# A change to a kernel

A Trainium2 kernel in raw Bass. Each change is traced through the code before it is run; then its result is given, and at the end why.

## The inputs

From the reference program:

~~~python
D_MODEL = 1024
BATCH = 1
SEQ = 256
DEPTH = 2
DEC_BATCH = 8
DEC_SEQ = 4
PAST_LEN = 2048
PAGE_SIZE = 128
N_EVEN = (DEPTH + 1) // 2
N_ODD = DEPTH // 2
H_A = 4
DK_A = D_MODEL // 16
DV_A = D_MODEL // 8
GK_RANK = 16
GATE_NORM = 16.0
GLA_CHUNK = 16
POOL_WINDOWS = (2, 4, 8, 16)
POOL_CH = D_MODEL // 2
POOL_GROUP = POOL_CH // len(POOL_WINDOWS)
POOL_BUF = max(POOL_WINDOWS) - 1
IN_A = 2 * H_A * DK_A + 2 * H_A * DV_A + GK_RANK + POOL_CH
MIX_A = H_A * DV_A + POOL_CH
H_C = 4
DK_C = D_MODEL // H_C
DV_C = 2 * DK_C
RET_CHUNK = 64
IN_C = 2 * H_C * DK_C + 2 * H_C * DV_C
MIX_C = H_C * DV_C
N_EXPERTS = 64
N_GROUPS = 8
TOPK_GROUPS = 4
TOP_K = 8
D_EXPERT = D_MODEL // 4
D_SHARED = D_MODEL // 4
ROUTED_SCALE = 2.5
P_DIM = 256
ALPHA = (2.0 * DEPTH) ** 0.25
BETA = (8.0 * DEPTH) ** -0.25
NORM_EPS = 1e-5
kernel_name = 'gla_pool_retnet_moe_deepnorm_step'
F32 = jnp.float32
~~~

The reference program's inputs, by name, type and shape:

~~~text
x_prompt: float32 [1, 256, 1024]
x_sample: float32 [8, 4, 1024]
state_gla: float32 [1, 8, 4, 64, 128]
state_pool: float32 [1, 8, 15, 512]
state_ret: float32 [1, 8, 4, 256, 512]
p_prompt: float32 [2, 1, 256, 256]
p_sample: float32 [2, 8, 4, 256]
w_in_a: float32 [1, 1024, 2064]
w_gk2: float32 [1, 16, 256]
b_gk: float32 [1, 256]
g_norm_a: float32 [1, 128]
w_pool: float32 [1, 4, 128, 128]
b_pool: float32 [1, 4, 128]
pool_scale: float32 [1, 512]
w_out_a: float32 [1, 1024, 1024]
w_in_c: float32 [1, 1024, 6144]
w_out_c: float32 [1, 2048, 1024]
ln1_g: float32 [2, 1024]
ln1_b: float32 [2, 1024]
ln2_g: float32 [2, 1024]
ln2_b: float32 [2, 1024]
w_router: float32 [2, 1024, 64]
router_bias: float32 [2, 64]
w_exp_gate: float32 [2, 64, 1024, 256]
w_exp_up: float32 [2, 64, 1024, 256]
w_exp_down: float32 [2, 64, 256, 1024]
w_sh_gate: float32 [2, 1024, 256]
w_sh_up: float32 [2, 1024, 256]
w_sh_down: float32 [2, 256, 1024]
w_ple_gate: float32 [2, 1024, 1024]
w_ple_proj: float32 [2, 256, 1024]
~~~

## The kernel

This version passes the check below. Parts that the changes do not touch are left out, as marked.

~~~python
from contextlib import ExitStack
import numpy as np
import concourse.bass as bass
# ... lines 4 to 9 stand in the diff
ACT = mybir.ActivationFunctionType
AX = mybir.AxisListType
P = 128
D = 1024
SEQ = 256
NSEQ = 8
DSEQ = 4
PAST = 2048
TS = NSEQ * DSEQ
T = SEQ + TS
CH = [(0, 128), (128, 128), (256, TS)]
# ... lines 21 to 23 left out
H = 4
# ... lines 25 to 33 left out
E = 64
# ... lines 35 to 37 left out
DE = 256
ROUTED = 2.5
PD = 256
ALPHA = (2.0 * DEPTH) ** 0.25
# ... lines 42 to 51 stand in the diff
def uses(bank, pr, n):
    if not isinstance(pr, int):
        return (2, 3, 2)[bank] * pr + n
    short = max(pr - (PAIRS - 2), 0)
    return (2, 3, 2)[bank] * pr + n - (0, short, 0)[bank]
# ... lines 57 to 60 left out
    def take(self, n):
        a = self.ap[:, self.at:self.at + n]
        self.at += n
        assert self.at <= self.size, (self.at, self.size)
        return a
def constants():
# ... lines 67 to 73 stand in the diff
    first = np.where(t < SEQ, t % CA == 0, t % DSEQ == 0)
    causal = (p[:, None] // CA == p[None, :] // CA) & (p[:, None] <= p[None, :])
    s = np.arange(TS)
    causal_s = np.zeros((P, TS), bool)
    causal_s[:TS] = (s[:, None] // DSEQ == s[None, :] // DSEQ) & (s[:, None] <= s[None, :])
    inv = np.stack([1.0 / np.minimum(np.arange(16) + 1, w) for w in WINDOWS])
    even = [np.tile(1.0 - first, (P, 1)), causal * 1.0, causal_s * 1.0,
            (p[:, None] // CA == np.arange(8)[None, :]) * 1.0,
            ((p[:, None] // DSEQ) == np.arange(8)[None, :]) * 1.0,
            np.tile(inv.reshape(-1), (P, 1))]
# ... lines 84 to 93 left out
    ds = np.zeros((P, H, TS))
# ... lines 95 to 237 left out
def trunk(nc, A, O, C):
    GRP = plan_groups()
    PANELS = plan_panels()
    NUM, n = {}, 0
    for name, _ in PANELS:
        NUM[name] = n
        n += MOE_PANELS if name[0].startswith("moe") else 1
    LAST = {}
# ... lines 246 to 252 stand in the diff
    with ExitStack() as ctx:
        def sb(name, cols, dt=F32):
            return ctx.enter_context(nc.sbuf_tensor(name, [P, cols], dt))
        names = {}
        def sem(*name):
            key = "_".join(map(str, name))
            if key not in names:
                names[key] = ctx.enter_context(nc.semaphore(key))
            return names[key]
        W = sb("weights", SLOTS * PW)
        Xb = sb("x_tok", 3 * D)
        XTb = sb("x_feat", KC * T)
        LNb = sb("ln_rows", 2 * D)
        CC = sb("const", C[0].shape[1])
        SIDE = sb("side", 2048)
        SMb = sb("small", 480)
# ... lines 269 to 276 stand in the diff
        XT = XTb[:, :].rearrange("p (c t) -> p c t", c=KC)
        LN = LNb[:, :].rearrange("p (k n) -> p k n", k=2)
# ... lines 279 to 285 stand in the diff
        sm = Cut(SMb[:, :], 480)
        ones = sm.take(P)
        onesA = sm.take(P)
        onesC = sm.take(P)
        eps, zero1 = sm.take(1), sm.take(1)
        rbias = sm.take(E)
# ... lines 292 to 294 left out
        colmax, flagf = sm.take(1), sm.take(1)
# ... lines 296 to 318 left out
        DD = LXB.rearrange("p (g t) -> p g t", g=4)
# ... lines 320 to 361 left out
        LASTU = a.take(PW)
        LASTD0 = a.take(2048)
        HSf = a.take(2 * T).rearrange("p (f t) -> p f t", f=2)
        PT = a.take(2 * T).rearrange("p (f t) -> p f t", f=2)
        SC, MSK = (a.take(3 * E).rearrange("p (j e) -> p j e", j=3) for _ in range(2))
        LASTD = LASTD0, AR[:, a.at:a.at + 2048]
        SEL, MK, MR, CUM = (a.take(3 * E).rearrange("p (j e) -> p j e", j=3) for _ in range(4))
        PIN = a.take(3 * PD).rearrange("p (j n) -> p j n", j=3)
        WR = a.take(KC * E)
        assert a.at >= PW + 4096 + 2 * T * 2 + 2 * 3 * E
        G8 = a.take(24 * 8).rearrange("p (g k) -> p g k", g=24)
        GS, RK = a.take(24), a.take(24)
        GT8, GE8 = (a.take(192) for _ in range(2))
# ... lines 375 to 390 stand in the diff
        def halves_of(panel):
            return panel[:, 0:2048], panel[:, 2048:4096]
        def wp(num):
            s = num % SLOTS
            return W[:, s * PW:(s + 1) * PW]
        bank_full = [sem("bank_full", b) for b in range(8)]
        bank_free = [sem("bank_emptied", b) for b in range(8)]
        slot_full = [sem("panel_landed", s) for s in range(SLOTS)]
        phase_end = sem("phase_end")
        def bank(name):
            return PS[:, GRP[name][0], :]
# ... lines 402 to 410 left out
        def full(eng, name):
            b, u = GRP[name]
            eng.wait_ge(bank_full[b], u + 1)
        def emptied(eng, name):
            b, u = GRP[name]
            eng.wait_ge(bank_free[b], u + 1)
        def landed(eng, name):
            n = NUM[name]
            eng.wait_ge(slot_full[n % SLOTS], 32 * (n // SLOTS + 1))
        class Steps:
# ... lines 421 to 427 left out
            def run(self, ins):
                ins.then_inc(self.sem, 1)
                self.n += 1
                self.last = (self.sem, self.n)
            def free(self, ins, name):
                b, u = GRP[name]
                ins.then_inc(bank_free[b], 1)
# ... lines 435 to 463 left out
        def tokens(eng, dst, src, s):
            pr, sa = src
            eng.dma_start(dst[:, 0:2, :], pr.rearrange("(j p) n -> p j n", p=P)).then_inc(s, 16)
            eng.dma_start(dst[0:TS, 2, :], sa).then_inc(s, 16)
# ... lines 468 to 471 left out
        def norm_rows(eng, l, k):
            for i, nm in enumerate((f"ln{k}_g", f"ln{k}_b")):
                eng.dma_start(norm_place(l, k)[i], A[nm][l:l + 1, :].broadcast_to([P, D])).then_inc(sem("ln_in", l, k), 16)
        @block.sync
        def _(sp):
            def wait_slot(num):
                if num >= SLOTS:
                    g = LAST[num - SLOTS]
                    if g[0].startswith("moe"):
                        sp.wait_ge(bank_full[g[1]], GRP[(g[0],)][g[1]] + g[2])
                    else:
                        full(sp, g)
            def panel(name, parts):
                num = NUM[name]
                wait_slot(num)
                for dst, src in parts(wp(num)):
                    sp.dma_start(dst, src).then_inc(slot_full[num % SLOTS], 16)
# ... lines 489 to 503 left out
            tokens(sp, X, (A["x_prompt"][0], A["x_sample"].rearrange("b s d -> (b s) d")), sem("x_in"))
            for l in range(DEPTH):
                if l % 2 == 0:
# ... lines 507 to 510 left out
                    sp.dma_start(wgk2[0:RANK, :], A["w_gk2"][0]).then_inc(g, 16)
                    sp.dma_start(bgk, A["b_gk"][0].rearrange("(f p) -> p f", p=P), allow_slow_non_contiguous=True).then_inc(g, 16)
                    panel(("qk",), split_cols(wi, 0))
                    sp.dma_start(CE, C[1]).then_inc(sem("even_table"), 16)
                    sp.dma_start(spl[0:NSEQ * PBUF, :], A["state_pool"][0].rearrange("b t c -> (b t) c")).then_inc(sem("old_inputs"), 16)
                    panel(("v",), split_cols(wi, VCOL))
                    sp.dma_start(gnorm, A["g_norm_a"][0].rearrange("(p o) -> p o", o=1), allow_slow_non_contiguous=True).then_inc(s, 16)
                    sp.dma_start(bpool, A["b_pool"][0].rearrange("g p -> p g"), allow_slow_non_contiguous=True).then_inc(s, 16)
                    sp.dma_start(pscale, A["pool_scale"][0].rearrange("(g p) -> p g", p=P), allow_slow_non_contiguous=True).then_inc(s, 16)
                    sp.dma_start(wpool.rearrange("p (g n) -> p g n", g=4), A["w_pool"][0].rearrange("g c d -> c g d")).then_inc(s, 16)
                    panel(("u",), split_cols(wi, UCOL))
                    for f in range(2):
                        for r in range(2):
                            sp.dma_start(gs0[64 * r:64 * r + 64, f, :, :],
                                         A["state_gla"][0][:, 2 * f + r].rearrange("b k v -> k b v")).then_inc(s, 16)
# ... lines 526 to 540 left out
                n0 = NUM[(f"moe{l}",)]
                base = GRP[(f"moe{l}",)]
                def expert_panel(num, e0, k, dst=None, s=None):
                    dst = halves_of(wp(num)) if dst is None else dst
                    s = slot_full[num % SLOTS] if s is None else s
                    if k < 2:
                        halves = [(A["w_exp_gate"], e0 + k), (A["w_exp_up"], e0 + k)]
                    else:
                        halves = [(A["w_exp_down"], e0), (A["w_exp_down"], e0 + 1)]
                    for q, (w, e) in enumerate(halves):
                        if isinstance(e, int):
                            src = w[l, e:e + 1]
                        else:
                            src = w[l, bass.ds(e, 1)]
                        c = KC if k < 2 else 2
                        sp.dma_start(dst[q],
                                     src.rearrange("o (p c) n -> (o p) (c n)", c=c)).then_inc(s, 16)
                for pr in range(2):
                    for k in range(3):
                        if NUM[(f"shgu{l}",)] + (4 if l % 2 == 0 else 2) == n0 + 3 * pr + k:
                            sp.wait_ge(phase_end, 4 * (2 * l + 1))
                            sp.dma_start(WR, A["w_router"][l].rearrange("(p c) n -> p (c n)", c=KC)).then_inc(sem("router_in"), 16)
                            sp.dma_start(rbias, A["router_bias"][l:l + 1, :].broadcast_to([P, E])).then_inc(sem("rbias_in"), 16)
                            sp.dma_start(WSD, A["w_sh_down"][l].rearrange("(f p) n -> p f n", p=P)).then_inc(sem("shared_down_in"), 16)
                            tokens(sp, PIN, (A["p_prompt"][l, 0], A["p_sample"][l].rearrange("b s d -> (b s) d")), sem("p_in"))
                        wait_slot(n0 + 3 * pr + k)
                        expert_panel(n0 + 3 * pr + k, 2 * pr, k)
# ... lines 568 to 582 stand in the diff
                            else:
                                sp.wait_ge(bank_full[0], base[0] + 2 * u - 3 + 4 * it)
                            expert_panel(n0 + 3 * u + k, 4 * it + 2 * u, k)
                with sp.Fori(1, PAIRS // 2 - 1) as it:
                    two_pairs(it)
                two_pairs(PAIRS // 2 - 1)
                tp = lambda w: w.rearrange("(f p) n -> p f n", p=P)
                panel((f"proj{l}",), lambda dst: [
                    (dst[:, 1024 * f:1024 * f + 1024], tp(A["w_ple_proj"][l])[:, f, :]) for f in range(2)])
                for n in range(2):
                    panel((f"pg{l}", n), split_cols(A["w_ple_gate"][l], 512 * n))
                for b in range(2):
                    sp.wait_ge(bank_full[b], base[b] + LOOP_USES[b])
                with sp.If(go > 0):
                    sp.sem_inc(sem("ov_y", l), 1)
                    with sp.Fori(0, 4) as m:
                        with sp.Fori(0, PAIRS) as pr:
                            sp.wait_ge(sem("ov_y", l), m * PAIRS + pr + 1)
                            for k in range(3):
                                dst = wp(n0 + MOE_PANELS - 3 + k)
# ... lines 603 to 608 left out
                    sp.wait_ge(sem("ov_y", l), 4 * PAIRS + 1)
                sp.nop()
        def even_pe(pe, st, begin, end, feat, tok):
# ... lines 612 to 706 left out
            for f in range(2):
                for k in range(2):
                    h = 2 * f + k
                    for j in range(2):
                        last = pe.matmul(outs[f][:, k, P * j:P * j + P], V[:, j, P * h:P * h + P],
                                         AT[:, h, P * j:P * j + P], start=False, stop=(k == 1 and j == 1),
                                         skip_group_check=True)
# ... lines 714 to 722 left out
        def odd_pe(pe, st, begin, end, feat, tok, fold):
            for kind, h, i in odd_schedule():
# ... lines 725 to 790 left out
                elif kind == "outp":
                    emptied(pe, ("ratt", h))
                    for g in range(2):
                        ps = begin(("roT", h, g)).rearrange("p (f t) -> p f t", f=2)
                        for k in range(2):
                            vf = slice(P * (2 * g + k), P * (2 * g + k) + P)
                            pe.matmul(ps[:, k, :], V[:, 0, vf], RAT[:, 0:SEQ], start=(k == 0), stop=False,
                                      skip_group_check=True)
# ... lines 799 to 801 left out
                elif kind == "outs":
# ... lines 803 to 805 left out
                    for f in range(4):
                        vf = slice(P * f, P * f + P)
                        pe.matmul(ps[:, f, :], V[0:TS, 2, vf], RAT[0:TS, SEQ + P:SEQ + P + TS], start=(f == 0), stop=False,
                                  skip_group_check=True)
# ... lines 810 to 832 left out
        def _(pe):
            st = Steps(pe, None)
            order = iter(group_order())
            def begin(name):
                assert next(order) == name, name
                b, u = GRP[name]
                if u:
                    pe.wait_ge(bank_free[b], u)
                return PS[:, b, :]
            def end(ins, name):
                b, u = GRP[name]
                ins.then_inc(bank_full[b], 1)
# ... lines 845 to 890 left out
            for l in range(DEPTH):
# ... lines 892 to 932 left out
                for j, (o, r) in enumerate(CH):
                    for jj in range(j):
                        pe.matmul(ps[0:r, E * j:E * j + E], ones[:, 0:r], MSK[:, jj, :], start=(jj == 0), stop=False)
                    last = pe.matmul(ps[0:r, E * j:E * j + E], tri[0:r, 0:r], MSK[0:r, j, :], start=(j == 0), stop=True)
# ... lines 937 to 940 left out
                pe.wait_ge(sem("colmax"), l + 1)
                ps = begin((f"flag{l}",))
                end(pe.transpose(ps[0:1, 0:P], colmax, ident), (f"flag{l}",))
                base = GRP[(f"moe{l}",)]
                n0 = NUM[(f"moe{l}",)]
# ... lines 946 to 969 stand in the diff
                    for c in range(4):
                        last = pe.transpose(ps[:, c * P:c * P + P], xc[:, 4 * q + c, :], ident)
                    return last
                def gate_up(u, w, ps):
                    for c in range(KC):
                        for s in range(2):
                            rhs = w[s].rearrange("p (m c n) -> p m c n", m=2, c=KC)[:, :, c, :]
                            last = pe.matmul(ps[64 * s:64 * s + 64, :], XGT[u][:, c, 64 * s:64 * s + 64], rhs,
                                             start=(c == 0), stop=(c == KC - 1))
                    return last
# ... lines 980 to 984 left out
                def down(u, n, w, ps):
                    wd = [x.rearrange("p (c n) -> p c n", c=2) for x in w]
# ... lines 987 to 991 left out
                for k in range(2):
                    pe.wait_ge(sem("onehot", l), k + 1)
# ... lines 994 to 997 left out
                for j, (o, r) in enumerate(CH):
                    for n in range(2 if j < 2 else 1):
                        ps = begin((f"sum{l}", j, n))
                        for c in range(2):
                            if j < 2:
                                pe.matmul(ps, HSf[:, c, o:o + r], WSD[:, c, 512 * n:512 * n + 512], start=(c == 0),
# ... lines 1004 to 1011 stand in the diff
                for q in range(2):
                    end(turn_rows(0, q, begin((f"rows{l}", q))), (f"rows{l}", q))
                assert next(order) == (f"moe{l}",)
                for q in range(2):
                    emptied(pe, (f"rows{l}", q))
                for b in range(3):
                    pe.wait_ge(bank_free[b], base[b])
                def two_pairs(it):
                    for u in range(2):
                        v = 1 - u
                        pr = 2 * it + u
# ... lines 1023 to 1035 stand in the diff
                            turn_rows(v, 0, PS[:, 1, :]).then_inc(bank_full[1], 1)
                            pe.wait_ge(bank_free[2], base[2] + uses(2, pr, 0))
# ... lines 1038 to 1043 stand in the diff
                            pe.wait_ge(sem("onehot", l), pr + 3)
                            pe.wait_ge(bank_free[1], base[1] + uses(1, pr, 1))
                            meta(u, pr + 2, PS[:, 1, :]).then_inc(bank_full[1], 1)
                        pe.wait_ge(bank_free[0], base[0] + uses(0, pr, 1))
                        pe.wait_ge(bank_free[2], base[2] + uses(2, pr, 0 if last else 1))
                        turn_hidden(u, PS[:, 2, :]).then_inc(bank_full[2], 1)
                        if not first:
                            for n in range(2):
# ... lines 1052 to 1059 stand in the diff
                            pe.wait_ge(slot_full[n % SLOTS], 32 * (n // SLOTS + 1) + 32 * it)
                        down(u, 0, wd, PS[:, 0, :]).then_inc(bank_full[0], 1)
                        pe.wait_ge(bank_free[1], base[1] + uses(1, pr, 0 if last else 1 if tail else 2))
                        down(u, 1, wd, PS[:, 1, :]).then_inc(bank_full[1], 1)
                two_pairs(0)
                with pe.Fori(1, PAIRS // 2 - 1) as it:
                    two_pairs(it)
                two_pairs(PAIRS // 2 - 1)
# ... lines 1068 to 1073 stand in the diff
                last_panels = [wp(n0 + MOE_PANELS - 3 + k) for k in range(3)]
                with pe.If(go > 0):
                    with pe.Fori(0, 4) as m:
                        with pe.Fori(0, PAIRS) as pr:
                            s = m * PAIRS + pr
                            pe.wait_ge(sem("ov_onehot", l), s + 1)
                            meta(0, pr, PS[:, 0, :]).then_inc(sem("ov_meta", l), 1)
                            rows(0, 0, PS[:, 1, :])
                            rows(0, 1, PS[:, 2, :]).then_inc(sem("ov_rows", l), 1)
# ... lines 1083 to 1085 left out
                            gate_up(0, last_panels[0:2], PS[:, 0, :]).then_inc(sem("ov_gu", l), 1)
                            pe.wait_ge(sem("ov_hidden", l), s + 1)
                            turn_hidden(0, PS[:, 2, :]).then_inc(sem("ov_hT", l), 1)
                            pe.wait_ge(sem("ov_hTc", l), s + 1)
                            down(0, 0, halves_of(last_panels[2]), PS[:, 0, :])
                            down(0, 1, halves_of(last_panels[2]), PS[:, 1, :]).then_inc(sem("ov_y", l), 1)
                            pe.wait_ge(sem("ov_yc", l), s + 1)
# ... lines 1093 to 1095 left out
                    pe.wait_ge(sem("ov_summed", l), 4 * PAIRS)
# ... lines 1097 to 1122 left out
        def _(act):
            st = Steps(act, sem("act_steps"))
            def copy(dst, src, **k):
                return act.activation(dst, src, ACT.Copy, **k)
# ... lines 1127 to 1140 left out
            for l in range(DEPTH):
# ... lines 1142 to 1196 left out
                else:
                    def one_sequence(h, b):
# ... lines 1199 to 1202 left out
                        st.tell(copy(KDB[b % 2], KH, scale=own_k[:, b:b + 1]), sem("sequence_keys"))
# ... lines 1204 to 1263 left out
                        if j == 2:
                            keep_strips(f"out{l}")
                        norm_root(l, 1, j, j)
                st.phase()
# ... lines 1268 to 1274 stand in the diff
                ps = bank((f"router{l}",))
                st.run(act.activation(SC[:, 0:2, :], ps[:, 0:2 * E].rearrange("p (j e) -> p j e", j=2), ACT.Sigmoid))
                st.free(act.activation(SC[0:TS, 2, :], ps[0:TS, 2 * E:3 * E], ACT.Sigmoid), (f"router{l}",))
                def shared(f):
                    full(act, (f"sh{l}", f))
                    st.free(act.activation(HSf[:, f, :], bank((f"sh{l}", f))[:, 0:T], ACT.Silu), (f"sh{l}", f))
# ... lines 1281 to 1289 left out
                base = GRP[(f"moe{l}",)]
# ... lines 1291 to 1297 left out
                def two_pairs(it):
                    for u in range(2):
                        pr = 2 * it + u
                        tail = isinstance(it, int) and it > 0
                        last = tail and u == 1
                        act.wait_ge(bank_full[0], base[0] + uses(0, pr, 1))
                        act.activation(HS[u], PS[:, 0, 0:DE], ACT.Silu).then_inc(sem("silu", l), 1)
                        if not last:
                            for q in range(2):
                                act.wait_ge(bank_full[1 + q], base[1 + q] + uses(1 + q, pr, 1))
# ... lines 1308 to 1315 stand in the diff
                two_pairs(PAIRS // 2 - 1)
                with act.If(go > 0):
                    with act.Fori(0, 4) as m:
                        with act.Fori(0, PAIRS) as pr:
                            s = m * PAIRS + pr
                            act.wait_ge(sem("ov_rows", l), s + 1)
                            rows(0, 0, PS[:, 1, :])
                            rows(0, 1, PS[:, 2, :]).then_inc(sem("ov_xgt", l), 1)
                            act.wait_ge(sem("ov_gu", l), s + 1)
                            act.activation(HS[0], PS[:, 0, 0:DE], ACT.Silu).then_inc(sem("ov_silu", l), 1)
# ... lines 1326 to 1332 stand in the diff
                    o, r = CH[j]
                    for n in range(2):
                        full(act, (f"pw{l}", j, n))
                        pp = PP[0:r, j, 512 * n:512 * n + 512]
                        st.empty((f"pw{l}", j, n), r, lambda ps, c: copy(pp[:, c], ps))
# ... lines 1338 to 1470 left out
        def odd_dve(dve, st, TT, TSc, STT, norm, residual):
            gam = [1.0 - 2.0 ** (-5.0 - h) for h in range(H)]
            dve.wait_ge(sem("odd_in"), 16)
            for kind, h, i in odd_schedule():
                if kind == "qkh" and i % 2:
# ... lines 1476 to 1490 left out
                    st.tell(TT(RQ[:, 2 * m + 1, :], RT[:, 0, :], RT[:, 1, :], ALU.add), sem("roped"))
                elif kind == "scores":
# ... lines 1493 to 1521 left out
                    st.tell(TT(KH[64:128, :], KSC[64:128, :], KH[64:128, :], ALU.subtract), sem("keys_split"))
# ... lines 1523 to 1527 left out
                    st.tell(TT(V4[96:128, :], v[96:128, :], V4[96:128, :], ALU.subtract), sem("values_split"))
# ... lines 1529 to 1546 left out
                    if i:
                        norm(1, 1, h, h, sem("x_mid", 1))
        def experts_dve(dve, st, TT, TSc, STT, l, x_half, norm):
            R3 = [P, 3, E]
# ... lines 1551 to 1557 stand in the diff
            dve.wait_ge(sem("scores_cleared"), l + 1)
            st.run(TT(SEL, SC, rbias.unsqueeze(1).broadcast_to(R3), ALU.add))
            sel8 = SEL.rearrange("p j (g k) -> p (j g) k", g=EG)
            st.after
# ... lines 1562 to 1564 left out
            st.run(TT(GS, G8[:, :, 0], G8[:, :, 1], ALU.add))
# ... lines 1566 to 1592 left out
            st.run(TSc(MSK[:, 0:2, :], MR[:, 0:2, :], -1.5 * BIG, None, ALU.is_lt))
            st.run(TSc(MSK[0:TS, 2, :], MR[0:TS, 2, :], -1.5 * BIG, None, ALU.is_lt))
            st.after.nop().then_inc(sem("chosen"), 1)
            st.run(TT(MR, SC, MSK, ALU.mult))
            st.after
            st.run(dve.tensor_reduce(DEN, MR, AX.X, ALU.add))
            st.after
            st.run(TSc(DEN, DEN, 1e-20, None, ALU.add))
            st.after
# ... lines 1602 to 1610 stand in the diff
                st.free(TT(HSf[:, f, :], HSf[:, f, :], bank((f"sh{l}", 2 + f))[:, 0:T], ALU.mult), (f"sh{l}", 2 + f))
            shared(0)
            full(dve, (f"cum{l}",))
            ps = bank((f"cum{l}",))
            st.run(STT(CUM[:, 0:2, :], ps[:, 0:2 * E].rearrange("p (j e) -> p j e", j=2), 1.0, MSK[:, 0:2, :], ALU.add, ALU.mult))
            st.run(STT(CUM[0:TS, 2, :], ps[0:TS, 2 * E:3 * E], 1.0, MSK[0:TS, 2, :], ALU.add, ALU.mult))
            st.free(dve.tensor_copy(PT[:, :, SEQ:T], ps[:, 256:256 + 2 * TS].rearrange("p (f t) -> p f t", f=2)), (f"cum{l}",))
            st.after
            st.run(TSc(POS[:, 0:2, 0:E], CUM[:, 0:2, :], -1.0, None, ALU.add))
# ... lines 1620 to 1642 stand in the diff
            full(dve, (f"flag{l}",))
            st.free(dve.tensor_reduce(flagf[0:1, :], bank((f"flag{l}",))[0:1, 0:P], AX.X, ALU.max), (f"flag{l}",))
            st.after
            st.tell(TSc(flagi[0:1, :], flagf[0:1, :], BLK - 0.5, None, ALU.is_gt), sem("flag_ready"))
            onehot(1, 1, 0).then_inc(sem("onehot", l), 1)
# ... lines 1648 to 1655 stand in the diff
            go = dve.value_load(flagi[0:1, 0:1], min_val=0, max_val=1)
            def two_pairs(it):
                for u in range(2):
                    v = 1 - u
# ... lines 1660 to 1679 stand in the diff
            two_pairs(PAIRS // 2 - 1)
            with dve.If(go > 0):
                full(dve, (f"sum{l}", 1, 1))
# ... lines 1683 to 1697 stand in the diff
            def summed(i):
                j = ORD[i]
                if j == 2:
                    name = (f"sum{l}", 2, 0)
                    full(dve, name)
                    for q in range(4):
                        x = X[0:TS, 2, 256 * q:256 * q + 256]
                        ins = STT(x, x, ALPHA, bank(name)[TS * q:TS * q + TS, 0:256], ALU.mult, ALU.add)
# ... lines 1706 to 1719 left out
            def gate(i):
                j = ORD[i]
                r = CH[j][1]
                for n in range(2):
# ... lines 1724 to 1728 left out
                    st.tell(TT(x, x, SG[n][0:r, :], ALU.add), sem("gated", l))
# ... lines 1730 to 1738 left out
        def _(dve):
            st = Steps(dve, sem("dve_steps"))
            TT, TSc, STT = dve.tensor_tensor, dve.tensor_scalar, dve.scalar_tensor_tensor
# ... lines 1742 to 1786 left out
        def even_pool(pool, st, store):
# ... lines 1788 to 1798 left out
            for g, w in enumerate(WINDOWS):
                for kind in range(2):
                    if kind == 0:
# ... lines 1802 to 1804 left out
                        dst = DD[:, g, 0:SEQ].unsqueeze(1)
                    else:
# ... lines 1807 to 1809 left out
                        dst = DD[:, g, SEQ:T].rearrange("p (b t) -> p b t", b=NSEQ)
# ... lines 1811 to 1845 left out
        def odd_pool(pool, st, store):
            def rows(x):
                return x.rearrange("(p e) v -> p e v", e=2)
            def load(k):
                h, i = k // (NSEQ + 1), k % (NSEQ + 1)
                if i:
                    pool.dma_start(S0[k % NS0], rows(A["state_ret"][0, i - 1, h])).then_inc(sem("s0_in", k % NS0), 16)
# ... lines 1853 to 1866 left out
        def experts_pool(pool, st, store, l):
# ... lines 1868 to 1870 left out
            base = GRP[(f"moe{l}",)]
# ... lines 1872 to 1880 left out
            for u in range(2):
                pool.wait_ge(sem("gather_rows"), PAIRS * l + u + 1)
                gather(u, sem("gathered", u))
            def two_pairs(it):
                for u in range(2):
                    pr = 2 * it + u
                    if isinstance(it, int) and u == 0:
                        pool.wait_ge(bank_full[1], base[1])
                        pool.wait_ge(bank_full[2], base[2])
                    else:
                        pool.wait_ge(bank_full[1], base[1] + 3 * pr - 2)
                        pool.wait_ge(bank_full[2], base[2] + 2 * pr - 1)
                    pool.wait_ge(sem("gather_rows"), PAIRS * l + pr + 3)
                    gather(u, sem("gathered", u))
# ... lines 1895 to 1900 stand in the diff
            st = Steps(pool, sem("pool_steps"))
            st.run(pool.memset(ones, 1.0))
            st.run(pool.memset(onesA, 1.0 / DVA))
# ... lines 1904 to 1908 left out
            def store(dst, src, s):
                pool.dma_start(dst, src).then_inc(s, 16)
            for l in range(DEPTH):
# ... lines 1912 to 1917 left out
                if l == DEPTH - 1:
                    for i, j in enumerate(ORD):
                        o, r = CH[j]
                        pool.wait_ge(sem("x_out", l), i + 1)
                        dst = O["y_prompt"][0, o:o + r, :] if j < 2 else O["y_sample"].rearrange("b s d -> (b s) d")
                        store(dst, X[0:r, j, :], sem("stored"))
# ... lines 1924 to 1953 left out
~~~

## The check

Each version is built for the chip and then run in the instruction-level simulator with its race detector on. The run must end, and the outputs must be finite and agree with the reference within bounds. A version can fail by a data race, a semaphore race, a deadlock, NaN or inf, wrong values, a read of memory that it has not written, or a refusal by the build. The simulator fills memory that was never written with NaN and refuses most reads of bytes that still belong to an earlier tile.

## Change 1, to the kernel above

~~~diff
--- before.py
+++ after.py
@@ -4,6 +4,7 @@
 from concourse import mybir
 F32 = mybir.dt.float32
 F32R = mybir.dt.float32r
+BF16 = mybir.dt.bfloat16
 U32 = mybir.dt.uint32
 I32 = mybir.dt.int32
 ALU = mybir.AluOpType
@@ -42,10 +43,11 @@
 EPS = 1e-5
 BLK = 64
 PAIRS = E // 2
-MOE_PANELS = 3 * PAIRS - 2
+MOE_PANELS = 3 * PAIRS - 3
 SLOTS = 6
 PW = 4096
 FAR = 4096.0
+COLS = 6
 BIG = 1e30
 EP = E + 8
 LOOP_USES = {0: 2 * PAIRS, 1: 3 * PAIRS - 3, 2: 2 * PAIRS - 1}
@@ -67,7 +69,7 @@
     p = np.arange(P)
     common = [np.eye(P), (p[:, None] < p[None, :]) * 1.0,
               np.tile(np.arange(BLK * 5), (P, 1)),
-              np.stack([p + o - FAR - T for o, _ in CH], 1),
+              np.stack([p + o + 1 - (p + o + 1) % 2 for o, _ in CH] + [(p + o + 1) % 2 for o, _ in CH], 1),
               np.tile((np.arange(8)[None, :] < np.arange(8)[:, None]).reshape(-1), (P, 1)),
               np.tile(np.eye(TS), (4, 4))]
     t = np.arange(T)
@@ -246,7 +248,8 @@
     for name, g in PANELS:
         if name[0].startswith("moe"):
             l = int(name[0][3:])
-            for k in range(MOE_PANELS):
+            LAST[NUM[name] + MOE_PANELS - 1] = (f"moe{l}", 0, uses(0, PAIRS - 1, 1))
+            for k in range(MOE_PANELS - 1):
                 LAST[NUM[name] + k] = (f"moe{l}", 1, uses(1, k // 3 + 1, 0)) if k % 3 == 2 else (f"moe{l}", 0, uses(0, k // 3, 1))
         else:
             LAST[NUM[name]] = g
@@ -269,8 +272,8 @@
         ASZ = 16830
         AR = sb("arena", ASZ)
         SPLIT = sb("split", 1024, F32R)
-        YROWS = sb("y_rows", 1024)
-        TOH = sb("token_rows", 2 * T)
+        YLOW = sb("y_low", 1024, F32R)
+        TOH = sb("token_rows", 2 * T, F32R)
         PS = ctx.enter_context(nc.psum_tensor("ps", [P, 8, 512], F32))
         xd = nc.dram_tensor("x_rows", (T, D), F32, kind="Internal").ap()
         X = Xb[:, :].rearrange("p (j n) -> p j n", j=3)
@@ -279,7 +282,7 @@
         cc = Cut(CC[:, :], C[0].shape[1])
         ident, tri = cc.take(P), cc.take(P)
         iota = cc.take(BLK * 5)
-        slotc = cc.take(3)
+        tok_even, tok_odd = cc.take(3), cc.take(3)
         tri8 = cc.take(64)
         fold_all = cc.take(P)
         fold4 = fold_all[:, 0:TS]
@@ -375,16 +378,19 @@
         T8 = a.take(24).rearrange("p (j k) -> p j k", j=3)
         DEN = a.take(3)
         POS = a.take(3 * EP).rearrange("p (j e) -> p j e", j=3)
-        TAB = a.take(3 * EP * 2).rearrange("p (j e k) -> p j e k", j=3, e=EP)
-        OH = [a.take(3 * P).rearrange("p (j a k) -> p j a k", j=3, a=2) for _ in range(2)]
+        TAB = a.take(3 * E * COLS // 2).bitcast(BF16).rearrange("p (j e k) -> p j e k", j=3, e=E)
+        OH = [a.take(3 * P // 2).bitcast(BF16).rearrange("p (j a k) -> p j a k", j=3, a=2) for _ in range(2)]
+        OHF = a.take(3 * P).rearrange("p (j a k) -> p j a k", j=3, a=2)
+        YF = a.take(D)
         META = [a.take(2) for _ in range(2)]
         GI = [a.take(1).bitcast(U32) for _ in range(2)]
         XG = [a.take(D) for _ in range(2)]
         HS = [a.take(DE) for _ in range(2)]
         HH = [a.take(DE) for _ in range(2)]
         HT = [a.take(2 * P).rearrange("p (c t) -> p c t", c=2) for _ in range(2)]
-        Y = YROWS[:, :]
+        YHI, YLO = SPLIT[:, :], YLOW[:, :]
         TOK = [TOH[:, T * i:T * i + T] for i in range(2)]
+        NEXTD = LNb[:, :], SIDE[:, :]
         WSD = SIDE[:, :].rearrange("p (f n) -> p f n", f=2)
         XGT = [XTb[:, D * i:D * i + D].rearrange("p (c t) -> p c t", c=KC) for i in range(2)]
         SG = [SIDE[:, 512 * i:512 * i + 512] for i in range(2)]
@@ -568,15 +574,24 @@
                 expert_panel(None, E - 2, 1, halves_of(LASTU), sem("last_pair_in"))
                 for q in range(2):
                     if q:
-                        sp.wait_ge(sem("colmax"), l + 1)
+                        sp.wait_ge(sem("onehot", l), 1)
                     sp.dma_start(LASTD[q], A["w_exp_down"][l, E - 2 + q].rearrange("(p c) n -> p (c n)", c=2)
                                  ).then_inc(sem("last_pair_in"), 16)
                 sp.wait_ge(sem("flag_ready"), l + 1)
                 go = sp.value_load(flagi[0:1, 0:1], min_val=0, max_val=1)
+                for q in range(2):
+                    if q:
+                        sp.wait_ge(sem("sums_opened"), l + 1)
+                    sp.dma_start(NEXTD[q], A["w_exp_down"][l, E - 4 + q].rearrange("(p c) n -> p (c n)", c=2)
+                                 ).then_inc(sem("last_pair_in"), 16)
                 def two_pairs(it):
                     for u in range(2):
                         for k in range(3):
-                            if isinstance(it, int) and u == 1 and k:
+                            if isinstance(it, int) and (u == 1 and k or k == 2):
+                                continue
+                            if isinstance(it, int) and u == 1:
+                                wait_slot(n0 + MOE_PANELS - 1)
+                                expert_panel(n0 + MOE_PANELS - 1, E - 2, 0)
                                 continue
                             if k == 2:
                                 sp.wait_ge(bank_full[1], base[1] + 3 * u - 3 + 6 * it)
@@ -946,24 +961,26 @@
                 def meta(u, pr, ps):
                     for j, (o, r) in enumerate(CH):
                         tb = TAB[0:r, j].rearrange("p e k -> p (e k)")
-                        rhs = tb[:, 4 * pr:4 * pr + 4] if isinstance(pr, int) else tb[:, bass.ds(4 * pr, 4)]
-                        last = pe.matmul(ps[:, 0:4], OH[u][0:r, j].rearrange("p a k -> p (a k)"), rhs,
+                        rhs = tb[:, 12 * pr:12 * pr + 12] if isinstance(pr, int) else tb[:, bass.ds(12 * pr, 12)]
+                        last = pe.matmul(ps[:, 0:12], OH[u][0:r, j].rearrange("p a k -> p (a k)"), rhs,
                                          start=(j == 0), stop=(j == 2))
                     return last
                 def sums(j, n, u, stop=False):
                     if j == 2:
                         for q in range(4):
-                            last = pe.matmul(PS[TS * q:TS * q + TS, 7, 0:256], TOK[u][:, SEQ:T], Y[:, 256 * q:256 * q + 256],
-                                             start=False, stop=stop, skip_group_check=True)
+                            last = pe.matmul(PS[TS * q:TS * q + TS, 7, 0:256], TOK[u][:, SEQ:T].bitcast(F32),
+                                             YF[:, 256 * q:256 * q + 256], start=False, stop=stop, skip_group_check=True)
                         return last
-                    return pe.matmul(bank((f"sum{l}", j, n)), TOK[u][:, P * j:P * j + P], Y[:, 512 * n:512 * n + 512],
-                                     start=False, stop=stop, skip_group_check=True)
+                    for y in (YHI, YLO):
+                        last = pe.matmul(bank((f"sum{l}", j, n)), TOK[u][:, P * j:P * j + P], y[:, 512 * n:512 * n + 512],
+                                         start=False, stop=stop and y is YLO, skip_group_check=True)
+                    return last
                 def rows(u, q, ps):
                     for c in range(4):
                         for j, (o, r) in enumerate(CH):
                             xc = X[0:r, j, :].rearrange("p (m c) -> p c m", c=KC)
                             last = pe.matmul(ps[:, c * P:c * P + P], xc[:, 4 * q + c, :],
-                                             OH[u][0:r, j].rearrange("p a k -> p (a k)"), start=(j == 0), stop=(j == 2))
+                                             OHF[0:r, j].rearrange("p a k -> p (a k)"), start=(j == 0), stop=(j == 2))
                     return last
                 def turn_rows(u, q, ps):
                     xc = XG[u].rearrange("p (m c) -> p c m", c=KC)
@@ -1004,8 +1021,10 @@
                                           stop=False, skip_group_check=True)
                                 continue
                             for q in range(4):
-                                pe.matmul(ps[TS * q:TS * q + TS, 0:256], HSf[:, c, o:o + r], WSD[:, c, 256 * q:256 * q + 256],
-                                          start=(c == 0), stop=False, skip_group_check=True)
+                                opened = pe.matmul(ps[TS * q:TS * q + TS, 0:256], HSf[:, c, o:o + r],
+                                                   WSD[:, c, 256 * q:256 * q + 256],
+                                                   start=(c == 0), stop=False, skip_group_check=True)
+                opened.then_inc(sem("sums_opened"), 1)
                 pe.wait_ge(sem("flag_ready"), l + 1)
                 go = pe.value_load(flagi[0:1, 0:1], min_val=0, max_val=1)
                 pe.wait_ge(sem("gathered", 0), 8 * PAIRS * l + 16)
@@ -1023,13 +1042,15 @@
                         first = isinstance(it, int) and it == 0 and u == 0
                         tail = isinstance(it, int) and it > 0
                         last = tail and u == 1
-                        for k in range(1 if last else 2):
-                            n = n0 + 3 * u + k
-                            pe.wait_ge(slot_full[n % SLOTS], 32 * (n // SLOTS + 1) + 32 * it)
                         if last:
-                            pe.wait_ge(sem("last_pair_in"), 64 * (l + 1))
+                            n = n0 + MOE_PANELS - 1
+                            pe.wait_ge(slot_full[n % SLOTS], 32 * (n // SLOTS + 1))
+                        else:
+                            for k in range(2):
+                                n = n0 + 3 * u + k
+                                pe.wait_ge(slot_full[n % SLOTS], 32 * (n // SLOTS + 1) + 32 * it)
                         pe.wait_ge(bank_free[0], base[0] + uses(0, pr, 0))
-                        gate_up(u, [wp(n0 + 3 * u), LASTU if last else wp(n0 + 3 * u + 1)], PS[:, 0, :]).then_inc(bank_full[0], 1)
+                        gate_up(u, [wp(n0 + MOE_PANELS - 1), LASTU] if last else [wp(n0 + 3 * u), wp(n0 + 3 * u + 1)], PS[:, 0, :]).then_inc(bank_full[0], 1)
                         pe.wait_ge(bank_free[1], base[1] + uses(1, pr, 0))
                         if not last:
                             pe.wait_ge(sem("gathered", v), 8 * PAIRS * l + 16 + 16 * (it + u))
@@ -1038,6 +1059,7 @@
                             turn_rows(v, 1, PS[:, 2, :]).then_inc(bank_full[2], 1)
                         if not first:
                             pe.wait_ge(sem("token_onehot", l), pr)
+                            pe.wait_ge(sem("y_split", l), pr)
                             for n in range(2):
                                 sums(0, n, v)
                         if not tail:
@@ -1052,8 +1074,9 @@
                                 sums(1, n, v)
                             sums(2, 0, v)
                         pe.wait_ge(bank_free[2], base[2] + uses(2, pr, 1 if last else 2))
-                        if last:
-                            wd = LASTD
+                        if tail:
+                            wd = LASTD if u else NEXTD
+                            pe.wait_ge(sem("last_pair_in"), 96 * (l + 1))
                         else:
                             n = n0 + 3 * u + 2
                             wd = halves_of(wp(n))
@@ -1068,6 +1091,7 @@
                 for b in range(3):
                     pe.wait_ge(bank_free[b], base[b] + LOOP_USES[b])
                 pe.wait_ge(sem("token_onehot", l), PAIRS)
+                pe.wait_ge(sem("y_split", l), PAIRS)
                 for j in ORD:
                     for n in range(2 if j < 2 else 1):
                         end(sums(j, n, 1, True), (f"sum{l}", j, n))
@@ -1268,7 +1292,6 @@
                 for j, (o, r) in enumerate(CH):
                     act.wait_ge(sem("x_mid", l), j + 1)
                     act.dma_start(xd[o:o + r, :], X[0:r, j, :]).then_inc(sem("x_rows"), 16)
-                norm_rows(act, l, 2)
                 x_half(f"xTb{l}", range(3))
                 full(act, (f"router{l}",))
                 act.wait_ge(sem("scores_cleared"), l + 1)
@@ -1308,8 +1331,10 @@
                                 rows(1 - u, q, PS[:, 1 + q, :]).then_inc(bank_free[1 + q], 1)
                         act.wait_ge(bank_full[2], base[2] + uses(2, pr, 1 if last else 2))
                         copy(HT[u], PS[:, 2, 0:256].rearrange("p (c t) -> p c t", c=2)).then_inc(bank_free[2], 1)
+                        act.wait_ge(bank_full[0], base[0] + uses(0, pr, 2))
+                        copy(YF[:, 0:512], PS[:, 0, :]).then_inc(bank_free[0], 1)
                         act.wait_ge(bank_full[1], base[1] + uses(1, pr, 1 if last else 2 if tail else 3))
-                        copy(Y[:, 512:1024], PS[:, 1, :]).then_inc(bank_free[1], 1)
+                        copy(YF[:, 512:1024], PS[:, 1, :]).then_inc(bank_free[1], 1)
                 two_pairs(0)
                 with act.Fori(1, PAIRS // 2 - 1) as it:
                     two_pairs(it)
@@ -1326,7 +1351,8 @@
                             act.wait_ge(sem("ov_hT", l), s + 1)
                             copy(HT[0], PS[:, 2, 0:256].rearrange("p (c t) -> p c t", c=2)).then_inc(sem("ov_hTc", l), 1)
                             act.wait_ge(sem("ov_y", l), s + 2)
-                            copy(Y[:, 512:1024], PS[:, 1, :]).then_inc(sem("ov_high", l), 1)
+                            copy(YF[:, 0:512], PS[:, 0, :])
+                            copy(YF[:, 512:1024], PS[:, 1, :]).then_inc(sem("ov_y_copied", l), 1)
                 act.nop()
                 st.last = None
                 def project(j):
@@ -1551,7 +1577,10 @@
             x_half(f"xTb{l}", range(3))
             st.run(dve.memset(MSK, 0.0))
             st.run(dve.memset(POS, -1.0))
-            st.run(dve.memset(TAB, 0.0))
+            for j in range(3):
+                for k, t in ((3, tok_even), (4, tok_odd)):
+                    st.run(TSc(TAB[:, j, :, k], iota[:, 0:E], 0.0, t[:, j:j + 1], ALU.mult, ALU.add))
+            st.run(dve.memset(TAB[:, :, :, 5], -FAR))
             st.after
             emptied(dve, (f"router{l}",))
             dve.wait_ge(sem("rbias_in"), 16 * (l + 1))
@@ -1602,9 +1631,7 @@
             st.run(dve.reciprocal(DEN, DEN))
             st.after
             for j in range(3):
-                st.run(TSc(TAB[:, j, 0:E, 0], MR[:, j, :], DEN[:, j:j + 1], ROUTED, ALU.mult, ALU.mult))
-            for j in range(3):
-                st.run(TSc(TAB[:, j, 0:E, 1], MSK[:, j, :], 0.0, slotc[:, j:j + 1], ALU.mult, ALU.add))
+                st.run(TSc(MR[:, j, :], MR[:, j, :], DEN[:, j:j + 1], ROUTED, ALU.mult, ALU.mult))
             def shared(f):
                 full(dve, (f"sh{l}", 2 + f))
                 emptied(dve, (f"sh{l}", f))
@@ -1620,23 +1647,36 @@
             st.run(TSc(POS[0:TS, 2, 0:E], CUM[0:TS, 2, :], -1.0, None, ALU.add))
             st.after
             st.tell(dve.tensor_reduce(colmax, POS, AX.XY, ALU.max), sem("colmax"))
-            def onehot(u, pr, off):
+            st.after
+            st.run(dve.tensor_copy(TAB[:, :, :, 0], MR))
+            st.after
+            st.run(TT(MR, MR, TAB[:, :, :, 0], ALU.subtract))
+            st.after
+            st.run(dve.tensor_copy(TAB[:, :, :, 1], MR))
+            st.after
+            st.run(TT(MR, MR, TAB[:, :, :, 1], ALU.subtract))
+            st.after
+            st.run(dve.tensor_copy(TAB[:, :, :, 2], MR))
+            def onehot(u, pr, off, dst=None):
                 pos = POS[:, :, 2 * pr:2 * pr + 2] if isinstance(pr, int) else POS[:, :, bass.ds(2 * pr, 2)]
                 it_ = iota[:, 0:BLK] if isinstance(off, int) else iota[:, bass.ds(off, BLK)]
                 for j in range(3):
-                    last = TT(OH[u][:, j], it_.unsqueeze(1).broadcast_to([P, 2, BLK]),
+                    last = TT((OH[u] if dst is None else dst)[:, j], it_.unsqueeze(1).broadcast_to([P, 2, BLK]),
                               pos[:, j].unsqueeze(2).broadcast_to([P, 2, BLK]), ALU.is_equal)
                 return last
             def meta(u, ps):
-                dve.tensor_copy(META[u][0:64, :], ps[0:64, 0:2])
-                return dve.tensor_copy(META[u][64:128, :], ps[64:128, 2:4])
-            def gather_rows(u, ps):
-                TSc(GI[u][0:64, :], ps[0:64, 1:2], FAR + T, None, ALU.add)
-                return TSc(GI[u][64:128, :], ps[64:128, 3:4], FAR + T, None, ALU.add)
+                dve.tensor_reduce(META[u][0:64, :], ps[0:64, 0:6].rearrange("p (k c) -> p k c", c=3), AX.X, ALU.add)
+                return dve.tensor_reduce(META[u][64:128, :], ps[64:128, 6:12].rearrange("p (k c) -> p k c", c=3), AX.X, ALU.add)
+            def gather_rows(u):
+                return TSc(GI[u], META[u][:, 1:2], FAR - 1, None, ALU.add)
             def token_onehot(u):
-                return TSc(TOK[u], iota[:, 0:T], -FAR - T, META[u][:, 1:2], ALU.add, ALU.is_equal)
+                return TSc(TOK[u], iota[:, 0:T], 1 - FAR, META[u][:, 1:2], ALU.add, ALU.is_equal)
             def hidden(u):
                 return STT(HH[u], HS[u], META[u][:, 0:1], PS[:, 0, DE:2 * DE], ALU.mult, ALU.mult)
+            def y_high():
+                return dve.tensor_copy(YHI, YF)
+            def y_low():
+                return TT(YLO, YF, YHI.bitcast(F32), ALU.subtract)
             base = GRP[(f"moe{l}",)]
             st.after
             onehot(0, 0, 0).then_inc(sem("onehot", l), 1)
@@ -1648,8 +1688,9 @@
             shared(1)
             for k in range(2):
                 full(dve, (f"lists{l}", k))
-                gather_rows(k, bank((f"lists{l}", k))).then_inc(sem("gather_rows"), 1)
                 st.free(meta(k, bank((f"lists{l}", k))), (f"lists{l}", k))
+                st.after
+                gather_rows(k).then_inc(sem("gather_rows"), 1)
             st.after
             onehot(0, 2, 0).then_inc(sem("onehot", l), 1)
             dve.wait_ge(sem("flag_ready"), l + 1)
@@ -1660,20 +1701,23 @@
                     pr = 2 * it + u
                     tail = isinstance(it, int) and it > 0
                     last = tail and u == 1
-                    dve.wait_ge(bank_free[1], base[1] + uses(1, pr, 0))
                     dve.wait_ge(bank_full[0], base[0] + uses(0, pr, 1))
                     dve.wait_ge(sem("silu", l), pr + 1)
                     hidden(u).then_inc(bank_free[0], 1)
                     token_onehot(u).then_inc(sem("token_onehot", l), 1)
                     if not tail:
                         dve.wait_ge(bank_full[1], base[1] + uses(1, pr, 2))
-                        dve.wait_ge(sem("gathered", u), 8 * PAIRS * l + 16 * it + 16)
-                        gather_rows(u, PS[:, 1, :]).then_inc(sem("gather_rows"), 1)
                         dve.wait_ge(sem("token_onehot", l), pr + 1)
                         meta(u, PS[:, 1, :]).then_inc(bank_free[1], 1)
                         onehot(v, pr + 3, 0).then_inc(sem("onehot", l), 1)
-                    dve.wait_ge(bank_full[0], base[0] + uses(0, pr, 2))
-                    dve.tensor_copy(Y[:, 0:512], PS[:, 0, :]).then_inc(bank_free[0], 1)
+                        dve.wait_ge(bank_free[1], base[1] + uses(1, pr, 2))
+                        dve.wait_ge(sem("gathered", u), 8 * PAIRS * l + 16 * it + 16)
+                        gather_rows(u).then_inc(sem("gather_rows"), 1)
+                    dve.wait_ge(bank_free[0], base[0] + uses(0, pr, 2))
+                    dve.wait_ge(bank_free[1], base[1] + uses(1, pr, 1 if last else 2 if tail else 3))
+                    y_high().then_inc(sem("y_high", l), 1)
+                    dve.wait_ge(sem("y_high", l), pr + 1)
+                    y_low().then_inc(sem("y_split", l), 1)
             two_pairs(0)
             with dve.Fori(1, PAIRS // 2 - 1) as it:
                 two_pairs(it)
@@ -1683,15 +1727,18 @@
                 with dve.Fori(0, 4) as m:
                     with dve.Fori(0, PAIRS) as pr:
                         s = m * PAIRS + pr
-                        onehot(0, pr, m * BLK + BLK).then_inc(sem("ov_onehot", l), 1)
+                        onehot(0, pr, m * BLK + BLK)
+                        onehot(0, pr, m * BLK + BLK, OHF).then_inc(sem("ov_onehot", l), 1)
                         dve.wait_ge(sem("ov_meta", l), s + 1)
                         meta(0, PS[:, 0, :]).then_inc(sem("ov_metac", l), 1)
                         dve.wait_ge(sem("ov_metac", l), s + 1)
                         token_onehot(0).then_inc(sem("ov_lists", l), 1)
                         dve.wait_ge(sem("ov_silu", l), s + 1)
                         hidden(0).then_inc(sem("ov_hidden", l), 1)
-                        dve.wait_ge(sem("ov_high", l), s + 1)
-                        dve.tensor_copy(Y[:, 0:512], PS[:, 0, :]).then_inc(sem("ov_yc", l), 1)
+                        dve.wait_ge(sem("ov_y_copied", l), s + 1)
+                        y_high().then_inc(sem("y_high", l), 1)
+                        dve.wait_ge(sem("y_high", l), PAIRS + s + 1)
+                        y_low().then_inc(sem("ov_yc", l), 1)
                         dve.wait_ge(sem("ov_summed", l), s + 1)
             dve.nop()
             st.last = None
@@ -1895,6 +1942,8 @@
             two_pairs(0)
             with pool.Fori(1, PAIRS // 2 - 1) as it:
                 two_pairs(it)
+            pool.wait_ge(bank_full[1], base[1] + uses(1, PAIRS - 1, 0))
+            norm_rows(pool, l, 2)
             st.last = None
         @block.gpsimd
         def _(pool):
~~~

### Trace

1. Hunks in order.
- BF16 is named. MOE_PANELS goes 94 to 93. COLS = 6. `slotc` becomes `tok_even` and `tok_odd`.
- LAST gets its own entry for the final panel.
- YROWS becomes YLOW (F32R), and TOH becomes F32R.
- Arena: TAB and OH turn bf16, OHF and YF are new. NEXTD covers LNb and SIDE.
- SP: the LASTD[1] wait moves from `colmax` to `onehot`. Two NEXTD loads are added and the tail panels change.
- PE: 12-column meta, split sums, OHF rows, `sums_opened`, new tail waits, `y_split`.
- ACT: `norm_rows` is removed and both halves of YF are copied.
- DVE: the table fill, META by reduction, `gather_rows` from META, `y_high` and `y_low`.
- The overflow path gets OHF and `ov_y_copied`. Pool gets `norm_rows`.

2. Arena. The takes run LASTU 4096, LASTD0 2048, HSf and PT 1152, SC and MSK 384: 7680. SEL..CUM add 768, PIN 768, WR 512: 9728, exactly the bound of the printed assert, so the cut starts at 0. Then G8 192, GS/RK 48, GT8/GE8 384, T8 24, DEN 3, POS 216 give 10595. TAB 576, OH 384, OHF 384, YF 1024 give 12963. META, GI 6, XG 2048, HS, HH, HT 1536 give 16553, under ASZ 16830. The bf16 views hold 1152 = 3·64·6 and 384 = 3·128 elements. Outside the arena only the constants grow, by 12 bytes; no total sum is needed.

3. Does LASTD[1] overwrite live MR? It covers 2048 columns from SEL: 768 + 768 + 512, so MR and CUM are inside, and MR is now read after `colmax`. The new wait is `sem("onehot", l), 1`. The first onehot follows `st.after` after `st.run(dve.tensor_copy(TAB[:, :, :, 2], MR))`. Closed by the moved wait.

4. Table values. A chosen row gives META[1] = even + odd − 4096 = token + 1 − 4096. The largest even part is 288, exact in bf16, as is −4096. `gather_rows` adds 4095 and gives the token. `token_onehot` compares iota − 4095 with it and matches. An empty row gives 0: index 4095, beyond T, and no match in iota below 288. The token columns of TAB are not masked, but POS is −1 for an unchosen expert, so the one-hot masks them. The weight is three bf16 parts, each remainder separated by `st.after`. Expert e has 6 columns, rows 0:64 read 0:6 and rows 64:128 read 6:12; both reductions give [64, 2]. The largest meta pair is 31, columns 372:384 = 64·6. Onehot pair 32 reads POS columns 64:66, inside EP 72.

5. META hazards. Is META read before its write has landed? The Trainium skill's Vector page warns that a same-engine read after write needs a semaphore. In the loop `meta` increments bank_free[1] to 3pr+2 and DVE waits `uses(1, pr, 2)` before `gather_rows`. The next increment, ACT's Y copy, needs `down(u, 1)`, which PE issues only after that same count, so nothing else can meet the wait early. `hidden` at pr reads META written at pr−2, already waited for; the deleted wait is thereby replaced. Before the loop, `st.free(meta...)` then `st.after` is the pattern also used for flagf and flagi; the body of `after` is left out. META overwrite waits `token_onehot` pr+1, and GI overwrite waits `gathered`.

6. Y path, pair pr. ACT waits bank_full[0] at 2pr+2, copies the low half, then waits bank_full[1] and copies the high half. DVE waits both bank_free counts: 2pr+2, and 3pr+3 (pair 30: 92; pair 31: 93+1−1 = 93, equal to LOOP_USES). `y_low` reads YHI after `y_high` pr+1. PE waits `y_split` pr before sums of pair pr−1. Can ACT rewrite YF while sums(2) or `y_low` reads it? Its copy follows down of pr, which PE issued after all sums of pr−1, themselves after `y_split` pr. PE matmuls complete in order by the Trainium skill's TensorE page. That same chain covers YHI and YLO. TOK[u] is rewritten after gate_up of pr; its sums ran at pr−1. In bank 0, ACT's copy follows DVE's `hidden` through the PE wait, so there is no bank conflict.

7. Is there a cycle? PE at pr waits y_split of pr−1. That needs ACT's copies at pr−1 (down already issued) and DVE's `gather_rows`, needing the finished gather of pr−1. Gather of pr+1 needs `gather_rows` of pr−1 and turn_rows already issued. No cycle.

8. Operands. TOK, YHI and YLO are all F32R and written by DVE as F32R. The j = 2 matmul takes both operands as F32. Meta takes bf16 on both sides. Overflow rows take X and OHF, both F32. The YF minus YHI operands start at the same partition.

9. Panels. Offsets 0..89 serve pairs 0–29, 90 and 91 pair 30, 92 pair 31. SP at it = 15: u = 0 loads k = 0, 1 of experts 60, 61; u = 1, k = 0 loads expert 62 into n0+92; LASTU holds 63. `wait_slot(n0+92)` uses LAST[n0+86] = uses(1, 29, 0) = 87, which is down of pair 28 done. PE waits slot_full at 32·(n//6+1), the matching occupancy. LAST[n0+92] = uses(0, 31, 1) = 63, gate_up of pair 31. proj, pg0 and pg1 take relative slots 3, 4, 5, and their predecessors 87, 88, 89 map to 59, 59, 90: correct. Overflow takes 90..92 on both SP and PE.

10. NEXTD. Six DMAs of 16 make 96 per layer, and PE waits `96 * (l + 1)` at pair 30, before LASTU is read at pair 31, so the deleted 64 wait is covered. The experts are 60, 61. Is SIDE overwritten while WSD is read? `opened.then_inc(sem("sums_opened"), 1)` sits on the last opening matmul, and SP waits for it before q = 1. PE reaches it before its own flag wait, with no need of NEXTD, so there is no cycle. LNb is written after `flag_ready`; the router path behind that needs x_mid, so the first norm is finished (its body is left out). SG comes after the expert loop on PE.

11. Norm 2 rows. Pool waits bank_full[1] at uses(1, 31, 0) = 92, which is down(30, 1); PE order also puts down(30, 0) behind it. Both NEXTD halves are then read, and SP's write landed before PE's wait passed. The rows arrive on the same `ln_in` semaphore; `norm_place` is left out.

12. Overflow. OH and OHF are both written before `ov_onehot`, whose increment is on the second. PE takes the next `ov_yc` only after ACT copied banks 0 and 1. y_high is waited for at PAIRS + s + 1, matching 32 loop increments. DVE waits `ov_summed` before the next onehot.

13. Weighing: no fault was found. The riskiest new access is the NEXTD pair laid over LNb and SIDE, closed by `sp.wait_ge(sem("sums_opened"), l + 1)` and Pool's bank_full[1] wait. What remains uncertain is in the left-out parts: `norm_place`, `after` and the total of semaphores. The forecast is a pass.

Verdict before the run: it passes the check (chance of passing: 84 in 100).

### Result

The version passed the check. It also gave the right result on a Trainium2 chip.

## Why change 1 passed

A near version failed with a data race:

~~~text
RaceCondition: Single-core race (core 0)
WRITE(arena) without proper synchronization with prior op READ(arena) which is DVE instruction #200, but this WRITE is only synchronized with DVE instructions through #195. The current op is SDMA packets on HWDGE queue of SP (qSPDynamicHW) engines 0,1,2,3,4,5,6,7,8,9,10,11,12,13,14,15 (#50 on engine 0).
Prior Instruction I-5169 : DVE TensorCopy wait:S[dve_steps]>=143 out=[dt.bfloat16@arena_set+21192:[[33660, 128], [6, 192]]] in=[dt.float32@arena_set+8064:[[16830, 128], [1, 192]]]  update:S[dve_steps]++1
[cut]
~~~

From that version to this one:

~~~diff
--- before.py
+++ after.py
@@ -575,5 +575,5 @@
                 for q in range(2):
                     if q:
-                        sp.wait_ge(sem("colmax"), l + 1)
+                        sp.wait_ge(sem("onehot", l), 1)
                     sp.dma_start(LASTD[q], A["w_exp_down"][l, E - 2 + q].rearrange("(p c) n -> p (c n)", c=2)
                                  ).then_inc(sem("last_pair_in"), 16)
~~~

The easiest break was the reuse of `MR`'s bytes. `LASTD[1]` starts at column 4096 + 2048 + 1152 + 384 = 7680 and covers 2048 columns. `MR` starts at 7680 + 192 + 192 = 8064, inside it. In the kernel before the change, DVE's weight table was filled from `MR` before the reduction that signals `colmax`, so that wait was enough. The change moves reads of `MR` past `colmax`: three copies into `TAB`, with two subtractions between them.

The near version kept `sp.wait_ge(sem("colmax"), l + 1)`. Its message names a DVE TensorCopy reading `arena_set+8064`, 192 columns, with output at bf16 element 21192 and step 6. `TAB` starts at column 10595, element 21190, so this is the third copy, into `TAB[:, :, :, 2]`. The SP write was ordered only through DVE #195, while this read is #200. Five printed compute instructions follow the reduction, so #195 is likely the reduction itself.

Here SP waits `sp.wait_ge(sem("onehot", l), 1)`. DVE's first increment of it comes after the third copy and an `st.after`. The deciding rule comes from the code and the message: the wait before an overwrite must cover the last read of those bytes.

The trace in hindsight. The forecast was right. Step 3 decided it: it found `MR` inside `LASTD[1]`, saw the reads now following `colmax`, and closed the risk with the line that separates the two versions. Step 13 named `NEXTD` as the riskiest access instead; the near run shows that the `LASTD[1]` wait was a real danger.

Step 2 inferred "so the cut starts at 0" from an assert that is only `>=`; the message's 8064 and 21192 confirm that start independently.

Steps 5 and 10 rest on the left-out bodies of `after` and the first norm, step 11 on `norm_place`. The pass settles these for the simulator, as well as semaphore space; the chip run gave right values.

To carry over. When a change moves reads of a buffer past the signal that lets a DMA overwrite its bytes, find the last read under every overlapping name and check that the DMA's wait is met only after that read completes.
